# Transformer block with state-space and pooling mixer, gated convolution FFN, embedding gate

A Trainium2 kernel in Tile, and a series of changes to it. Each change is traced through the code, then its result is given.

The kernel runs one block over 256 tokens of width 2048, with weights streamed from DRAM mostly through three `raw` slots and split by ScalarE and VectorE into a high F32R part and a low remainder. TensorE forms the large products from three F32R products, high by high, high by low and low by high, mostly in PSUM tiles of tag `main`, while smaller steps use the two banks of tag `misc`. Activations and intermediate panels live in 13 SBUF pages of tag `pg` and three half pages of tag `mid`. Small jobs such as `pool_mix`, `seg`, `cb`, `weigh` and `mix` wait in the list `work` and are traced by `aside()` between the steps of the projections. Tile derives the semaphores from the accesses and hands out the slots of each tag in the order of first writes, and `issue_after` adds order on a queue where the code asks for it.

## The inputs

The reference program's inputs, by name, type and shape:

~~~text
x: float32 [1, 256, 2048]
p: float32 [1, 1, 256, 256]
mix_norm_pre: float32 [1, 2048]
mix_norm_post: float32 [1, 2048]
w_in: float32 [1, 2048, 3616]
ssd_conv_w: float32 [1, 5, 1536]
ssd_conv_b: float32 [1, 1536]
ssd_dt_bias: float32 [1, 2, 16]
ssd_a_log: float32 [1, 2, 16]
ssd_d: float32 [1, 16]
ssd_norm: float32 [1, 1024]
pool_w: float32 [1, 4, 256, 256]
pool_scale: float32 [1, 1024]
w_out: float32 [1, 2048, 2048]
ffn_norm_pre: float32 [1, 2048]
ffn_norm_post: float32 [1, 2048]
w_ffn_up: float32 [1, 2048, 11264]
ffn_conv_w: float32 [1, 3, 5632]
ffn_conv_b: float32 [1, 5632]
w_ffn_down: float32 [1, 5632, 2048]
ple_norm_pre: float32 [1, 2048]
w_ple_gate: float32 [1, 2048, 2048]
w_ple: float32 [1, 256, 2048]
ple_norm_post: float32 [1, 2048]
~~~

## The kernel

This version passes the check below. Parts that the changes do not touch are left out, as marked.

~~~python
from contextlib import ExitStack, contextmanager, nullcontext
import numpy as np
import concourse.bacc as bacc
import concourse.bass as bass
import concourse.tile as tile
from concourse import mybir
from concourse.bass_utils import run_bass_kernel_spmd
from concourse.masks import make_identity
F32 = mybir.dt.float32
F32R = mybir.dt.float32r
AF = mybir.ActivationFunctionType
ALU = mybir.AluOpType
ORDERED = (mybir.EngineType.Activation, mybir.EngineType.DVE, mybir.EngineType.SP)
P = 128
L = 256
D = 2048
NK = D // P
DSSD = 1024
H = 16
DFF = 5632
NF = DFF // P
NPIECES = DFF // 32
DPLE = 256
WINDOWS = (2, 4, 8, 16)
EPS = 1e-6
NAMES = [
    "x", "p", "mix_norm_pre", "mix_norm_post", "w_in", "ssd_conv_w", "ssd_conv_b", "ssd_dt_bias",
    "ssd_a_log", "ssd_d", "ssd_norm", "pool_w", "pool_scale", "w_out", "ffn_norm_pre",
    "ffn_norm_post", "w_ffn_up", "ffn_conv_w", "ffn_conv_b", "w_ffn_down", "ple_norm_pre",
    "w_ple_gate", "w_ple", "ple_norm_post",
]
V_MIX, V_SCW, V_SCB, V_SN, V_PS, V_FN = 0, 16, 76, 88, 96, 104
V_FCW, V_PN, V_FCB, V_N = 120, 252, 268, 312
def pool_matrix():
    m = np.zeros((len(WINDOWS), L, L), np.float32)
    for gi, k in enumerate(WINDOWS):
        for t in range(L):
            lo, hi = max(t - k // 2, 0), min(t + (k - k // 2), L)
            m[gi, lo:hi, t] = np.float32(1.0) / np.float32(hi - lo)
            m[gi, t, t] -= 1.0
    return m
def build(nc, a, out):
    x = a["x"][0]
    w_dtu, w_xbc, w_z, w_out, w_up = a["w_dtu"], a["w_xbc"], a["w_z"], a["w_out_"], a["w_up"]
    w_down, w_gate, w_ple = a["w_down"], a["w_gate"], a["w_ple_"]
    out = out[0]
    with tile.TileContext(nc) as tc, \
            tc.tile_pool(name="const", bufs=1) as cp, \
            tc.tile_pool(name="weights", bufs=1) as wp, \
            tc.tile_pool(name="pages", bufs=1) as gp, \
            tc.tile_pool(name="small", bufs=1) as sp, \
            tc.tile_pool(name="dram", bufs=1, space=bass.MemoryType.DRAM) as dp, \
            ExitStack() as early, \
            tc.tile_pool(name="pmain", bufs=6, space=bass.MemoryType.PSUM) as pm, \
            tc.tile_pool(name="pmisc", bufs=2, space=bass.MemoryType.PSUM) as pc:
        def ins(r):
            return getattr(r, "ins", r)
        def page(name, dtype=F32):
            return gp.tile([P, 2048], dtype, tag="pg", bufs=13, name=name)
        def mid(name, dtype=F32):
            return gp.tile([P, 1024], dtype, tag="mid", bufs=3, name=name)
        def tiny(name, n=2):
            return sp.tile([P, n], F32, tag="tiny", bufs=40, name=name)
        def main(name):
            return [pm.tile([P, 512], F32, tag="main", name=f"{name}_{i}") for i in range(2)]
        def misc(name):
            return pc.tile([P, 512], F32, tag="misc", name=name)
        def mm(o, lhsT, rhs, start, stop):
            last["pe"] = ins(nc.tensor.matmul(o, lhsT, rhs, start=start, stop=stop, skip_group_check=True))
        ep = early.enter_context(tc.tile_pool(name="early", bufs=1))
        mhalf = cp.tile([P, 4], F32, name="mhalf")
        nc.gpsimd.memset(mhalf, -0.5)
        ident = cp.tile([P, P], F32, name="ident")
        make_identity(nc, ident)
        r0 = wp.tile([P, 2048], F32, tag="raw", bufs=3, name="dtur0")
        for n in range(2):
            first = ins(nc.scalar.dma_start(r0[:, n * 352:(n + 1) * 352], w_dtu[0][:, n * 352:(n + 1) * 352]))
        with tc.issue_after(first):
            nc.scalar.activation(tiny("tables", 1), mhalf[:, 0:1], AF.Exp)
        acc, acc2 = [main(f"dtu{t}") for t in range(2)], main("dtu2")
        warm = acc2[1]
        for i in range(16):
            nc.tensor.transpose(warm[:, :P], ident, ident)
        xt = [ep.tile([P, V_SCW + L], F32, name="xt0")] + [page(f"xt{i}") for i in (1, 2)]
        vt = cp.tile([P, V_N - V_SCW], F32, name="vt")
        small = ep.tile([P, 89 + 512], F32, name="small")
        last, sums_ = {}, {}
        def load(dst, src, ahead=False):
            with tc.issue_after(last["dma"]) if last and not ahead else nullcontext():
                return ins(nc.sync.dma_start(dst, src))
        def x_part(k):
            return xt[0][:, V_SCW:] if k == 0 else xt[1 + k // 9][:, (k - 1) % 8 * L:((k - 1) % 8 + 1) * L]
        def xload(k0, k1):
            c = ((k0 - 1) % 8) * L
            last["dma"] = load(xt[1 + k0 // 9][:, c:c + (k1 - k0) * L],
                               a["x_cols"][:, V_SCW + k0 * L:V_SCW + k1 * L])
        last["dma"] = load(xt[0], a["x_cols"][:, :V_SCW + L])
        dtb, alog, dsk = small[:, :32], small[:, 32:64], small[:, 64:80]
        mask = small[:, 80:592].rearrange("p (m f) -> p m f", m=4)
        low, among, four = small[:64, 592:593], small[:64, 593:597], small[:64, 597:601]
        def vec(i):
            return xt[0][:, i:i + 1] if i < V_SCW else vt[:, i - V_SCW:i - V_SCW + 1]
        spare, ready = {}, {}
        def split(name, src, nel, cuts=()):
            if name in ready:
                return ready.pop(name)
            if name in spare:
                hi, lo = spare.pop(name)
            else:
                hi = wp.tile([P, 1056], F32R, tag="whi", bufs=5, name=f"{name}h")
                lo = wp.tile([P, 1056], F32R, tag="wlo", bufs=5, name=f"{name}l")
            for c0, c1 in zip((0, *cuts), (*cuts, nel)):
                s = slice(c0, c1)
                last["act"] = ins(nc.scalar.copy(hi[:, s], src[:, s]))
                last["dve"] = ins(nc.vector.tensor_sub(lo[:, s], src[:, s], hi[:, s].bitcast(F32)))
            return hi, lo
        def raw(name, src=None):
            r = wp.tile([P, 2048], F32, tag="raw", bufs=3, name=name)
            if src is not None:
                last["dma"] = load(r, src, True)
            return r
        class Panel:
            def __init__(self, name, nk=NK):
                self.hi = [page(f"{name}h{i}", F32R) for i in range(0, nk, 8)]
                self.lo = [page(f"{name}l{i}", F32R) for i in range(0, nk, 8)]
            def __call__(self, k):
                s = slice((k % 8) * L, (k % 8 + 1) * L)
                return self.hi[k // 8][:, s], self.lo[k // 8][:, s]
        class Pairs:
            def __init__(self, name):
                self.pages = [page(f"{name}{i}", F32R) for i in range(0, NK, 4)]
            def both(self, k):
                return self.pages[k // 4][:, k % 4 * 512:(k % 4 + 1) * 512]
            def __call__(self, k):
                s = self.both(k)
                return s[:, :L], s[:, L:]
        def put(dst, src, scale):
            hi, lo = dst
            return (ins(nc.scalar.activation(hi, src, AF.Identity, scale=scale)),
                    ins(nc.vector.scalar_tensor_tensor(lo, src, scale, hi.bitcast(F32),
                                                       op0=ALU.mult, op1=ALU.subtract)))
        work = []
        chain = {}
        @contextmanager
        def in_order():
            block = nc.cur_bb.bb.instructions
            seen = {i.name for i in block}
            yield
            for i in block:
                if i.name in seen or i.engine not in ORDERED:
                    continue
                if i.engine in chain:
                    tc.add_manual_dep(i, chain[i.engine].name,
                                      mybir.DependencyInfo(mybir.DependencyClass.NoSync, mybir.DependencyReason.DATA),
                                      reason="in_order")
                chain[i.engine] = i
        def aside():
            for job in (work.pop(0) if work else ()):
                job()
        def columns(acc):
            c = 0
            for o in acc:
                yield o, c
                c += o.shape[-1]
        def block_sums(name, w, c0, k, held):
            pg = []
            def fetch():
                r = page(f"{name}b{c0}_{k}")
                pg.append(r)
                load(r, w[c0 // 1024, k // 2])
            def add():
                add_blocks(pg[0])
                if held:
                    sums_[name, c0, k] = pg[0], True
            def store():
                if not held:
                    t = dp.tile([P, 2048], F32, tag=f"{name}s{c0}_{k}", bufs=1, name=f"{name}s{c0}_{k}")
                    nc.gpsimd.dma_start(t, pg[0])
                    sums_[name, c0, k] = t, False
            return fetch, add, store
        def add_blocks(r):
            v = r.rearrange("p (b c) -> p b c", b=4)
            for i, j in ((1, 0), (0, 3), (3, 1), (2, 3)):
                nc.vector.tensor_add(v[:, i], v[:, i], v[:, j])
        def seven_products(name, stage, w, k0, c0, a_, acc, alt, start, stop):
            if (stage, c0, k0) in sums_:
                r = raw(f"{name}r")
                last["dma"] = load(r[:, 512:], w[c0 // 1024, k0 // 2][:, 512:], True)
                t, held = sums_[stage, c0, k0]
                if not held:
                    t = page(f"{name}t")
                    last["dma"] = load(t, sums_[stage, c0, k0][0], True)
            else:
                r = t = raw(f"{name}r", w[c0 // 1024, k0 // 2])
            b11 = split(f"{name}a", r[:, 512:1024], 512)
            b2 = split(f"{name}b", r[:, 1024:], 1024)
            if r is t:
                add_blocks(r)
            t42 = split(f"{name}d", t[:, 1024:], 1024)
            t31 = split(f"{name}c", t[:, :1024], 1024)
            for x, (wh, wl), c, o, own in (
                    ("a11", b11, 0, alt[0], True), ("a12", b2, 0, acc[0][0], False), ("a22", t42, 0, acc[1][0], False),
                    ("s4", b2, 512, acc[0][1], False), ("s2", t42, 512, alt[3], True), ("s1", t31, 512, alt[1], True),
                    ("s3", t31, 0, alt[2], True)):
                xh, xl = a_[x]
                for q, (xx, ww) in enumerate(((xh, wh), (xh, wl), (xl, wh))):
                    mm(o, xx, ww[:, c:c + 512], own and start and q == 0, own and stop and q == 2)
        def combine(name, acc, alt, cut):
            m = [mid(f"{name}v{i}") for i in range(2)]
            p1, s16, s165, s167 = (m[i // 2][:, i % 2 * 512:(i % 2 + 1) * 512] for i in range(4))
            add, sub = nc.vector.tensor_add, nc.vector.tensor_sub
            nc.scalar.copy(p1, alt[0])
            sub(s16, p1, alt[3])
            add(acc[0][0], acc[0][0], p1)
# ... lines 215 to 224 left out
            sub(acc[1][1], acc[1][1], s165)
        def token_major(name, w, c0, ks, get, acc, tail=1, fast=(), alt=None, sums=None, at=()):
            group, nu = [], len(ks) // 2
            for u in range(nu):
# ... lines 229 to 231 left out
                if u in fast:
# ... lines 233 to 235 left out
                    continue
                r = None if f"{name}{k0}_0" in ready else raw(f"{name}r{k0}", w[c0 // 1024, k0 // 2])
                for j in range(2):
                    group.append((k0 + j, *split(f"{name}{k0}_{j}", r and r[:, j * 1024:(j + 1) * 1024], 1024)))
                if nu - tail <= u < nu - 1:
                    continue
                order = [(t, o, g, q) for t in range(2) for o in columns(acc[t]) for g in group for q in range(3)] \
                    if u == nu - 1 or u - 1 in fast[-1:] else \
                    [(t, o, g, q) for g in group for t in range(2) for q in range(3) for o in columns(acc[t])]
                for t, (o, c), (k, wh, wl), q in order:
                    xh, xl = (v[:, t * P:(t + 1) * P] for v in get(k))
                    xx, ww = ((xh, wh), (xh, wl), (xl, wh))[q]
                    c = (c + 512 * (k + 1)) % 1024
                    mm(o, xx, ww[:, c:c + o.shape[-1]], k == ks[0] and q == 0, k == ks[-1] and q == 2)
                if u - 1 in fast[-1:]:
                    combine(name, acc, alt, nu - tail == u + 1 and tail > 1)
                group = []
                aside()
            if nu in at:
                at[nu]()
        def feature_major(name, w, get, acc):
            for u in range(4):
                r = raw(f"{name}r{u}", w[u])
                for j in range(2):
                    wh, wl = split(f"{name}{u}_{j}", r[:, j * 1024:(j + 1) * 1024], 1024)
                    for kk in range(2):
                        k = 4 * u + 2 * j + kk
# ... lines 263 to 269 left out
        def feature_pairs(n, part, get, acc):
            wh, wl = part
            for kk in range(4):
                k = 4 * n + kk
                for f in range(2):
                    s = slice(kk * 256 + f * P, kk * 256 + (f + 1) * P)
                    mm(acc[f], wh[:, s], get.both(k), k == 0, False)
                    mm(acc[f][:, L:], wl[:, s], get(k)[0], False, k == NK - 1)
        def total(o, acc):
            for f in range(2):
                nc.scalar.copy(o[:, f * L:(f + 1) * L], acc[f][:, L:])
                nc.vector.tensor_add(o[:, f * L:(f + 1) * L], o[:, f * L:(f + 1) * L], acc[f][:, :L])
        def rms(name, parts, scale, n=1):
            base = EPS
            for i, q in enumerate(parts):
                m = tiny(f"{name}m{i}", n)
                nc.gpsimd.tensor_scalar(m, q, scale, base, op0=ALU.mult, op1=ALU.add)
                base = m
            r = tiny(f"{name}r", n)
            nc.gpsimd.tensor_tensor(r, m, mhalf[:, :n], op=ALU.pow)
            return r
        def panel_part(name, pan, src, vcol, k0, k1):
            first = None
            for k in range(k0, k1, 2):
# ... lines 294 to 301 left out
            return first
        def row_rstd(name, src):
            r = []
            for t in range(2):
                q = tiny(f"{name}q{t}", 1)
                junk = page(f"{name}j{t}")
                nc.scalar.activation(junk, src[t], AF.Square, accum_out=q)
                r.append(rms(f"{name}{t}", [q], 1.0 / D))
            return r
        def along_tokens(name, r):
            rb = sp.tile([P, L], F32, tag="rb", bufs=1, name=name)
            ps = misc(f"{name}p")
            for t in range(2):
                w = mid(f"{name}w{t}")
                nc.vector.tensor_copy(w[:, :P], r[t][:, 0:1].to_broadcast([P, P]))
                mm(ps[:, t * P:(t + 1) * P], w[:, :P], ident, True, True)
            nc.vector.tensor_copy(rb, ps[:, :L])
            return rb
        def times_rows(name, acc, rb):
            o = mid(name)
            for i in range(2):
                nc.vector.tensor_tensor(o[:, i * 512:(i + 1) * 512].rearrange("p (f t) -> p f t", f=2),
                                        acc[i].rearrange("p (f t) -> p f t", f=2),
                                        rb.unsqueeze(1).to_broadcast([P, 2, L]), op=ALU.mult)
            return o
# ... lines 327 to 341 left out
        def x_panel(k0, k1):
            for k in range(k0, k1):
                done = put(hn(k), x_part(k), vec(V_MIX + k))
            return done
        front = x_panel(0, 1)
        for u in range(0, NK, 2):
            r = [wp.tile([P, 2048], F32, tag="raw", bufs=3, name=f"dtur{u}") if u else r0, page(f"dtur{u + 1}")]
            for j in range(2):
                k = u + j
                if k == 0:
                    last["dma"] = load(r[0][:, 704:1056], w_dtu[0][:, 704:1056])
                    xload(1, 2)
                    x_panel(1, 2)
                    continue
                for c0, c1 in ((0, 704), (704, 1056)) if k == 1 else ((0, 1056),):
                    last["dma"] = load(r[j][:, c0:c1], w_dtu[k][:, c0:c1])
                if k == 1:
                    xload(2, 4)
                elif k in (3, 5, 7):
                    xload(*{3: (4, 9), 5: (9, 13), 7: (13, 16)}[k])
                elif k == 4:
                    load(vt, a["columns"][:, :V_N - V_SCW])
                elif k == 6:
                    load(small, a["columns"][:, V_N - V_SCW:])
            if u:
                x_panel(u, u + 2)
            for j in range(2):
                k = u + j
                with tc.issue_after(front[0]), tc.issue_after(front[1]):
                    wh, wl = split(f"dtu{k}", r[j][:, :1056], 1056, ((352, 704), (704,))[k] if k < 2 else ())
                if k == 8:
                    half = last["act"], last["dve"]
                def part(t, q, ns=range(3)):
                    xh, xl = (v[:, t * P:(t + 1) * P] for v in hn(k))
                    xx, ww = ((xh, wh), (xh, wl), (xl, wh))[q]
                    for n in ns:
                        o = acc2[t][:, :352] if n == 2 else acc[t][n][:, :352]
                        mm(o, xx, ww[:, n * 352:(n + 1) * 352], k == 0 and q == 0, k == NK - 1 and q == 2)
                for a_ in ([(t, q, (n,)) for n in range(3) for q in (0, 2, 1) for t in range(2)] if k == 0 else
                           [(t, q) for t in range(2) for q in range(3)]):
                    part(*a_)
        with tc.issue_after(half[0]), tc.issue_after(half[1]):
            xs_ = [page(f"x{t}") for t in range(2)]
            for t in range(2):
                load(xs_[t], x[t * P:(t + 1) * P, :])
            rx = row_rstd("rx", xs_)
            seg_w = page("seg_w", F32R)
# ... lines 389 to 393 left out
            for a_ in range(4):
                nc.scalar.activation(seg_w[:32, a_], four[:32].unsqueeze(2).to_broadcast([32, 4, P]), AF.Copy,
                                     scale=-1.0)
                nc.scalar.copy(seg_x[32:64, a_], among[32:].unsqueeze(2).to_broadcast([32, 4, P]))
            aneg = ep.tile([P, 32], F32, name="aneg")
            nc.scalar.activation(aneg, alog, AF.Exp)
            nc.gpsimd.tensor_scalar(aneg, aneg, -1.0, None, op0=ALU.mult)
            pt = page("pt")[:, :512].rearrange("p (k t) -> p k t", k=2)
            load(pt, a["p_t"])
            pth = cp.tile([P, 2, L], F32R, name="pth")
            ptl = cp.tile([P, 2, L], F32R, name="ptl")
            nc.scalar.copy(pth, pt)
            nc.vector.tensor_sub(ptl, pt, pth.bitcast(F32))
        pmat = page("pmat")
        load(pmat, a["pool_matrix"])
        poolw = page("poolw")
        load(poolw, a["pool_w_"])
        dt = ep.tile([P, 2, 32], F32, name="dt")
        ut = page("u")
        for t in range(2):
            nc.vector.scalar_tensor_tensor(dt[:, t, :], acc[t][0][:, :32], rx[t], dtb, op0=ALU.mult, op1=ALU.add)
            nc.scalar.activation(ut[:, t * 1024:t * 1024 + 320], acc[t][0][:, 32:352], AF.Identity, scale=rx[t])
            nc.vector.tensor_scalar(ut[:, t * 1024 + 320:t * 1024 + 672], acc[t][1][:, :352], rx[t], None,
                                    op0=ALU.mult)
            nc.scalar.activation(ut[:, t * 1024 + 672:(t + 1) * 1024], acc2[t][:, :352], AF.Identity, scale=rx[t])
        rxb = along_tokens("rxb", rx)
        dtf = dt.rearrange("p t h -> p (t h)")
        e1, e2, e3 = (ep.tile([P, 64], F32, name=f"sp{i}") for i in range(3))
        nc.vector.tensor_scalar(e1, dtf, -1.0, None, op0=ALU.mult)
        nc.vector.tensor_tensor(e1, e1, dtf, op=ALU.min)
        nc.scalar.activation(e1, e1, AF.Exp)
        nc.vector.tensor_scalar(e2, e1, 2.0, None, op0=ALU.add)
        nc.vector.reciprocal(e2, e2)
        nc.vector.tensor_mul(e1, e1, e2)
        nc.vector.tensor_mul(e2, e1, e1)
        nc.vector.tensor_scalar(e3, e2, 1.0 / 15.0, None, op0=ALU.mult)
        for c in (13, 11, 9, 7, 5, 3):
            nc.vector.scalar_tensor_tensor(e3, e3, 1.0 / c, e2, op0=ALU.add, op1=ALU.mult)
        nc.vector.scalar_tensor_tensor(e3, e3, 1.0, e1, op0=ALU.add, op1=ALU.mult)
        nc.vector.tensor_scalar(e3, e3, 2.0, None, op0=ALU.mult)
        nc.vector.scalar_tensor_tensor(dtf, dtf, 0.0, e3, op0=ALU.max, op1=ALU.add)
        da = ep.tile([P, 2, 32], F32, name="da")
        da4 = ep.tile([P, 2, 2, 4, H], F32, name="da4")
        nc.vector.tensor_tensor(da, dt, aneg.unsqueeze(1).to_broadcast([P, 2, 32]), op=ALU.mult)
        for d in range(2):
            nc.vector.tensor_scalar(da4[:, :, d], da[:, :, d * H:(d + 1) * H].unsqueeze(2).to_broadcast([P, 2, 4, H]),
                                    1.0 - 2.0 * d, None, op0=ALU.mult)
        dec = ep.tile([P, 4, H], F32, name="dec")
        def decays():
            dps = misc("dps")
            for i, (m, t, d) in enumerate(((2, 0, 0), (3, 1, 1), (0, 1, 0), (1, 0, 1))):
                mm(dps[:, i * H:(i + 1) * H], mask[:, m, :], da[:, t, d * H:(d + 1) * H], True, True)
            nc.scalar.activation(dec.rearrange("p a h -> p (a h)"), dps[:, :64], AF.Exp)
            for d in range(2):
                nc.gpsimd.tensor_mul(dec[:, d, :], dec[:, d, :], dt[:, d, d * H:(d + 1) * H])
        ee = [page(f"E{t}") for t in range(2)]
        def seg_sums():
            cps = misc("cps")
            for a_ in range(4):
                mm(cps[:64, a_ * P:(a_ + 1) * P], da4[:, a_ // 2, a_ % 2].rearrange("p r h -> p (r h)"),
                   mask[:, 3 * (a_ % 2), :], True, True)
            hi, c = page("seg_h", F32R)[:64, :512], page("seg_c")[:64, :512]
            nc.scalar.copy(hi, cps[:64, :])
            nc.vector.scalar_tensor_tensor(c, hi.bitcast(F32), low, cps[:64, :], op0=ALU.mult, op1=ALU.add)
            c4 = c.rearrange("p (a l) -> p a l", a=4)
            for i in range(4):
                nc.scalar.activation(seg_x[:32, :, i, :], c4[:32], AF.Copy, scale=among[:32, i:i + 1])
            for i in range(4):
                nc.scalar.activation(seg_w[32:64, :, i, :], c4[32:], AF.Copy, scale=four[32:, i:i + 1])
        def seg(i):
            t, q = divmod(i, 4)
            ps = [misc(f"seg{i}{d}") for d in range(2)]
            for d in range(2):
                mm(ps[d], seg_w[:, 2 * t + d, q], seg_x[:, 2 * t + d].rearrange("p i l -> p (i l)"), True, True)
            e = ee[t][:, q * 512:(q + 1) * 512]
            nc.scalar.copy(e, ps[0])
            nc.vector.tensor_tensor(e, ps[1], e, op=ALU.min)
            nc.scalar.activation(e, e, AF.Exp)
        cat = Panel.__new__(Panel)
        cat.hi, cat.lo = [None, page("cath1", F32R)], [None, page("catl1", F32R)]
        mixt = page("mixt")
        def pool_mix(g):
            ps = misc(f"mx{g}")
            for c in range(2):
                for s, (t0, t1) in enumerate(((0, P + 8), (P - 8, L))):
                    mm(ps[:, c * L + t0:c * L + t1],
                       ut[:, s * 1024 + g * 256 + c * P:s * 1024 + g * 256 + (c + 1) * P],
                       pmat[:, (2 * g + s) * L + t0:(2 * g + s) * L + t1], s == 0, s == 1)
            nc.vector.tensor_copy(mixt[:, g * 512:(g + 1) * 512], ps)
        def pool_map(g):
            ps = misc(f"pw{g}")
            for d in range(2):
                for c in range(2):
                    mm(ps[:, d * L:(d + 1) * L], poolw[:, (2 * g + c) * 256 + d * P:(2 * g + c) * 256 + (d + 1) * P],
                       mixt[:, (2 * g + c) * L:(2 * g + c + 1) * L], c == 0, c == 1)
            for d in range(2):
                put(cat(8 + 2 * g + d), ps[:, d * L:(d + 1) * L], vec(V_PS + 2 * g + d))
        cbm = page("cbm")[:, :1536].rearrange("p (m g s l) -> p m g s l", m=3, g=2, s=2)
        xs = page("xs")
        def cb(cv, g):
            ps = misc(f"cb{g}")
            for s in range(2):
                mm(ps[:, s * L:(s + 1) * L], cv[:, g * L + s * P:g * L + (s + 1) * P],
                   cv[:, (2 + g) * L:(3 + g) * L], True, True)
            for s in range(2):
                dg = ps[:, s * L + s * P:s * L + (s + 1) * P]
                og = ps[:, s * L + (1 - s) * P:s * L + (2 - s) * P]
                for d in range(2):
                    nc.vector.scalar_tensor_tensor(cbm[:, d, g, s, :], dg, 0.25, mask[:, d, :],
                                                   op0=ALU.mult, op1=ALU.mult)
                nc.scalar.activation(cbm[:, 2, g, s, :], og, AF.Copy, scale=0.25)
        def xs_turn(cv, slab):
            for t in range(2):
                ps = misc(f"xt{slab}{t}")
                for f in range(4):
                    nc.tensor.transpose(ps[:, f * P:(f + 1) * P], cv[:, f * L + t * P:f * L + (t + 1) * P], ident)
                nc.scalar.activation(xs[:, t * 1024 + slab * 512:t * 1024 + (slab + 1) * 512], ps, AF.Copy, scale=0.5)
        def xbc(slab):
            acc = main(f"xbc{slab}")
            feature_major(f"xb{slab}", w_xbc[slab], hn, acc)
            sc = times_rows(f"xr{slab}", acc, rxb)
            cv = conv(f"cv{slab}", sc, 5, V_SCW + 4 * slab, 12, V_SCB + 4 * slab)
            th = mid(f"th{slab}")
            nc.scalar.activation(th, cv, AF.Tanh, scale=0.5)
            nc.vector.scalar_tensor_tensor(cv, th, 1.0, cv, op0=ALU.add, op1=ALU.mult)
            return cv
        def weigh(t, g):
            w = mid(f"w{t}{g}")
            for h in range(8):
                nc.scalar.activation(w[:, h * P:(h + 1) * P], cbm[:, 1, g, t, :], AF.Identity,
# ... lines 524 to 530 left out
        def by_head(ap_, n=H):
            return ap_.rearrange("p (h c) -> p h c", h=n)
        def far(t):
            xd[t] = page(f"xd{t}")[:, :1024]
            nc.vector.tensor_tensor(by_head(xd[t]), by_head(xs[:, t * 1024:(t + 1) * 1024]),
                                    dec[:, t, :].unsqueeze(2).to_broadcast([P, H, 64]), op=ALU.mult)
        def skip(t):
            nc.vector.tensor_tensor(by_head(y[:, t * 1024:(t + 1) * 1024]), by_head(xs[:, t * 1024:(t + 1) * 1024]),
                                    dsk.unsqueeze(2).to_broadcast([P, H, 64]), op=ALU.mult)
        def mix(t, g):
            c0 = t * 1024 + g * 512
            s = 1 - t
            po = misc(f"yo{t}{g}")
            with tc.issue_after(last["pe"]):
                mm(po, cbm[:, 2, g, s, :], xd[s][:, g * 512:(g + 1) * 512], True, True)
            tm = mid(f"ym{t}{g}")[:, :512]
            nc.vector.tensor_tensor(by_head(tm, 8), by_head(po, 8),
                                    dec[:, 2 + s, 8 * g:8 * g + 8].unsqueeze(2).to_broadcast([P, 8, 64]), op=ALU.mult)
            nc.vector.tensor_add(y[:, c0:c0 + 512], y[:, c0:c0 + 512], tm)
            pd = misc(f"yd{t}{g}")
            for h in range(8):
                mm(pd[:, h * 64:(h + 1) * 64], ee[t][:, (8 * g + h) * P:(8 * g + h + 1) * P],
                   xs[:, c0 + h * 64:c0 + (h + 1) * 64], True, True)
            nc.vector.tensor_add(y[:, c0:c0 + 512], y[:, c0:c0 + 512], pd)
        def job(f, *args):
            return lambda: f(*args)
        xd = {}
        work.extend([
            [],
            [job(pool_mix, 0), job(pool_mix, 1)],
            [job(pool_mix, 2), job(pool_mix, 3), job(decays), job(seg_sums)],
            [],
        ])
        bc = xbc(2)
        work.extend([
            [job(seg, 0), job(seg, 1), job(pool_map, 0), job(pool_map, 1)],
            [job(cb, bc, 0), job(cb, bc, 1), job(seg, 2), job(seg, 3)],
            [job(seg, 4), job(weigh, 0, 0), job(pool_map, 2)],
            [job(seg, 5), job(pool_map, 3)],
        ])
        xa = xbc(0)
        work.extend([
            [job(seg, 6)],
            [job(seg, 7), job(weigh, 0, 1)],
            [job(xs_turn, xa, 0)],
            [],
        ])
        xb = xbc(1)
        y = page("y")
        work.extend([
            [],
            [],
            [job(weigh, 1, 0)],
            [job(xs_turn, xb, 1), job(weigh, 1, 1)],
            [job(far, 1), job(skip, 0), job(far, 0), job(skip, 1)],
            [job(mix, 0, 0)],
            [job(mix, 0, 1), job(mix, 1, 0)],
            [job(mix, 1, 1)],
        ])
        zacc = [main(f"z{t}") for t in range(2)]
        token_major("z", w_z, 0, list(range(NK)), hn, zacc)
        assert not work
        zt = page("zt")
        rz = [tiny(f"rz{t}", 3) for t in range(2)]
        for t in range(2):
            nc.gpsimd.tensor_scalar(rz[t][:, 0:1], rx[t], 0.5, None, op0=ALU.mult)
            nc.gpsimd.tensor_mul(rz[t][:, 1:2], rz[t][:, 0:1], rz[t][:, 0:1])
            nc.gpsimd.tensor_scalar(rz[t][:, 1:2], rz[t][:, 1:2], 2.0 / DSSD, None, op0=ALU.mult)
            zs = zt[:, t * 1024:(t + 1) * 1024]
            ys = y[:, t * 1024:(t + 1) * 1024]
# ... lines 601 to 608 left out
            r = rms(f"yn{t}", [ss], rz[t][:, 1:2], n=2)
            nc.gpsimd.tensor_scalar(r, r, rz[t][:, 0:1], None, op0=ALU.mult)
            for g in range(2):
                yg = ys[:, g * 512:(g + 1) * 512]
                nc.vector.tensor_scalar(yg, yg, r[:, g:g + 1], None, op0=ALU.mult)
        cat.hi[0], cat.lo[0] = page("cath0", F32R), page("catl0", F32R)
        def y_turn(k):
            ps = misc(f"yt{k}")
            for j in range(2):
                for t in range(2):
                    nc.tensor.transpose(ps[:, (2 * j + t) * P:(2 * j + t + 1) * P],
                                        y[:, t * 1024 + (k + j) * P:t * 1024 + (k + j + 1) * P], ident)
            for j in range(2):
                put(cat(k + j), ps[:, j * L:(j + 1) * L], vec(V_SN + k + j))
        work.extend([[], [], [job(y_turn, 0), job(y_turn, 2)], [job(y_turn, 4), job(y_turn, 6)]])
        def gload(name, src):
            g = cp.tile([P, D], F32, tag="gain", name=name)
            load(g, src.partition_broadcast(P))
            return g
        def pair_sums(name, s, o, a11, a21, a12, a22):
            s1, s2, s3, s4 = (s[:, i * P:(i + 1) * P] for i in range(4))
            nc.vector.tensor_sub(s1, a22, a21)
            nc.vector.tensor_sub(s3, a11, a21)
            nc.vector.tensor_add(s2, s1, a11)
            nc.vector.tensor_sub(s4, a12, s2)
            nc.scalar.copy(o[:, :512], s[:, :512])
            nc.vector.tensor_sub(o[:, 512:], s[:, :512], o[:, :512].bitcast(F32))
            return sums_in(o)
        def sums_in(o):
            return {f"s{i + 1}": (o[:, i * P:(i + 1) * P], o[:, 512 + i * P:512 + (i + 1) * P]) for i in range(4)}
        class Sums:
            def __init__(self, name, pan):
                self.name, self.pan, self.pages, self.got = name, pan, [], {}
# ... lines 642 to 655 left out
        def sublayer(name, w, ks, get, gain, h, vnext, panel=Panel, fast=((), ()), sums=None, at=(), row=None):
            mg = [page(f"{name}m{t}") for t in range(2)]
            sq = [[], []]
            for half in range(2):
# ... lines 660 to 664 left out
                for t in range(2):
                    for n in range(2):
                        q = tiny(f"{name}q{t}{half}{n}", 1)
                        junk = sp.tile([P, 512], F32, tag="junk", bufs=1, name=f"{name}j{t}{half}{n}")
# ... lines 669 to 686 left out
        def ple(half):
            pl = page(f"pl{half}")
            acc = [main(f"ple{half}{t}") for t in range(2)]
            token_major(f"ple{half}", w_ple, half * 1024, [0, 1], lambda k: (pth[:, k, :], ptl[:, k, :]), acc)
            for t in range(2):
                for n in range(2):
                    nc.scalar.activation(pl[:, t * 1024 + n * 512:t * 1024 + (n + 1) * 512], acc[t][n],
                                         AF.Copy, scale=0.5)
            return pl
        early.close()
        lp = early.enter_context(tc.tile_pool(name="late", bufs=1))
# ... lines 698 to 704 left out
        def norms_row():
            rb = sp.tile([P, L], F32, tag="rb", bufs=1, name="rfb")
            ps = misc("rfbp")
            w = sp.tile([P, 512], F32, tag="junk", bufs=1, name="rfbw")
            def spread():
                for t in range(2):
                    nc.vector.tensor_copy(w[:, t * P:(t + 1) * P], rf[t][:, 0:1].to_broadcast([P, P]))
            def turn():
                with tc.issue_after(last["pe"]):
                    for t in range(2):
                        mm(ps[:, t * P:(t + 1) * P], w[:, t * P:(t + 1) * P], ident, True, True)
            def take():
                nc.vector.tensor_copy(rb, ps[:, :L])
                slab["rfb"] = rb
            return spread, turn, take
        h_kept = []
        for t in range(2):
            h_kept.append(dp.tile([P, D], F32, tag=f"h{t}", bufs=1, name=f"h_kept{t}"))
        pl_kept = dp.tile([P, D], F32, tag="pl", bufs=1, name="pl_kept")
# ... lines 724 to 738 left out
        def hid_part(k):
            return hid[k // 8][:, (k % 8) * L:(k % 8 + 2) * L]
        early_hs = {}
        def hid_split(k):
            t = lp.tile([P, 1024], F32R, tag="hs", bufs=2, name=f"hs{k}")
            nc.scalar.copy(t[:, :512], hid_part(k))
            nc.vector.tensor_sub(t[:, 512:], hid_part(k), t[:, :512].bitcast(F32))
            return t
        def first_hs(k):
            early_hs[k] = hid_split(k)
        def hid_sums_of(k, s, o):
            return pair_sums(f"he{k}", s, o, *(hid_part(k)[:, i * P:(i + 1) * P] for i in range(4)))
        def hid_sums_jobs(k):
            o = []
            def make():
                o.append(lp.tile([P, 1024], F32R, tag="hs", bufs=2, name=f"he{k}"))
                hid_sums_of(k, o[0][:, 512:].bitcast(F32), o[0])
            def store():
                kept[k] = dp.tile([P, 1024], F32, tag=f"hsum{k}", bufs=1, name=f"hsum{k}")
                nc.gpsimd.dma_start(kept[k], o[0].bitcast(F32))
            return make, store
# ... lines 760 to 765 left out
        def next_part():
            n = len(parts)
            if n < NPIECES:
                s, v, i = blocks[n // 4]
                name = f"u{'gv'[v]}{s}{i}"
                if n % 2 == 0:
                    slab["raw"] = raw(f"{name}r{n // 2 % 2}", w_up[v, s, i, n // 2 % 2])
                parts.append(split(f"{name}{n // 2 % 2}_{n % 2}", slab["raw"][:, n % 2 * 1024:(n % 2 + 1) * 1024], 1024))
        def gate_out(s, i, acc):
            if i == 0:
                slab[s] = mid(f"gr{s}"), mid(f"fc{s}"), mid(f"ft{s}")
            o = slab[s][0][:, i * 512:(i + 1) * 512]
            total(o, acc)
            if s or i:
                gate_norm(s, i)
        def gate_norm(s, i):
            v = slab[s][0][:, i * 512:(i + 1) * 512].rearrange("p (f t) -> p f t", f=2)
            nc.vector.tensor_tensor(v, v, slab["rfb"].unsqueeze(1).to_broadcast([P, 2, L]), op=ALU.mult)
# ... lines 784 to 792 left out
        def gelu(s, i):
            g = slab[s][1][:, i * 512:(i + 1) * 512]
            nc.scalar.activation(g, g, AF.Gelu_apprx_tanh)
        def value_out(s, i, acc):
            if s % 2 == i == 0:
                hid.append(page(f"hid{s // 2}"))
            c0 = (s % 2) * 1024 + i * 512
            hd = hid[s // 2][:, c0:c0 + 512]
            total(hd, acc)
            nc.vector.tensor_mul(hd, hd, slab[s][1][:, i * 512:(i + 1) * 512])
# ... lines 803 to 829 left out
        def get_hid(k):
            if k % 2 == 0:
                cur["t"] = early_hs.pop(k, None) or hid_split(k)
            o = (k % 2) * L
            return cur["t"][:, o:o + L], cur["t"][:, 512 + o:512 + o + L]
        hcache = {}
        def hid_get(k):
            if k not in hcache:
                hcache.clear()
                k0 = k - k % 2
                hcache[k0], hcache[k0 + 1] = get_hid(k0), get_hid(k0 + 1)
            return hcache[k]
        def hid_sums(k):
            (h1, l1), (h2, l2) = get_hid(k), get_hid(k + 1)
            o = mid(f"hd{k}", F32R)
            if k in kept:
                nc.gpsimd.dma_start(o.bitcast(F32), kept[k])
                d = sums_in(o)
            else:
                d = hid_sums_of(k, sp.tile([P, 512], F32, tag="junk", bufs=1, name=f"hs{k}"), o)
            return dict(d, a11=(h1[:, :P], l1[:, :P]), a12=(h2[:, :P], l2[:, :P]), a22=(h2[:, P:], l2[:, P:]))
        def ple_parts():
            r = raw("ple1r0", w_ple[1, 0])
            for j in range(2):
                ready[f"ple10_{j}"] = split(f"ple10_{j}", r[:, j * 1024:(j + 1) * 1024], 1024)
        def back():
            for t in range(2):
                h[t] = page(f"hb{t}")
                last["dma"] = load(h[t], h_kept[t])
        def first():
            r, hi, lo = page("gtf"), page("gtfh", F32R), page("gtfl", F32R)
            last["dma"] = load(r, w_gate[0, 0])
            for j in range(2):
                c = slice(j * 1024, (j + 1) * 1024)
                spare[f"gt00_{j}"] = hi[:, c], lo[:, c]
                ready[f"gt00_{j}"] = split(f"gt00_{j}", r[:, c], 1024)
# ... lines 866 to 877 left out
        half_up = cp.tile([P, 1], F32, name="half_up")
        nc.gpsimd.memset(half_up, 0.5)
        def rest_of(o):
            base = EPS * D
            for n, q in enumerate(sq[1]):
                m = tiny(f"go1m{n}", 1)
                nc.gpsimd.tensor_scalar(m, q, 1.0, base, op0=ALU.mult, op1=ALU.add)
                base = m
            nc.gpsimd.tensor_tensor(o, m, half_up, op=ALU.pow)
# ... lines 887 to 942 left out
    def cols(*vs):
        return np.concatenate([v.reshape(-1, P).T for v in vs], axis=1)
    def tiles(w, nk, nc):
        k, c = w.shape
        return w.reshape(k // P // nk, nk, P, c // nc, nc).transpose(3, 0, 2, 1, 4).reshape(c // nc, k // P // nk, P, nk * nc)
    def pairs(w):
        r = tiles(w, 2, 1024)
        return np.concatenate([r[..., 512:1024], r[..., :512], r[..., 1024:]], axis=-1)
# ... lines 951 to 971 left out
def masks():
    j = np.arange(P)[:, None]
    l = np.arange(P)[None, :]
    return np.stack([j <= l, j >= l, j > l, j < l]).astype(np.float32)
def head_rows():
    p = np.arange(P)[:, None]
    i = np.arange(4)[None, :]
    return np.concatenate([-((p // 16) % 2), p % 4 == i, -1.0 * (p % 16 // 4 == i)], axis=1).astype(np.float32)
def constants():
    return {"pool_matrix": pool_matrix().reshape(8, P, L).transpose(1, 0, 2).reshape(P, 8 * L)}
def kernel(**inputs):
# ... lines 983 to 990 left out
    aps = {n: nc.dram_tensor(n, v.shape, mybir.dt.from_np(v.dtype), kind="ExternalInput").ap()
           for n, v in arrays.items()}
    out = nc.dram_tensor("out", (1, L, D), F32, kind="ExternalOutput").ap()
# ... lines 994 to 997 left out
~~~

## The check

Each version is built for the chip and then run in the instruction-level simulator with its race detector on. The run must end, and the outputs must be finite and agree with the reference within bounds. A version can fail by a data race (a PSUM bank conflict among them), a semaphore race, a deadlock, NaN or inf, wrong values, a read of memory that it has not written, or a refusal by the build. The simulator fills memory that was never written with NaN and refuses most reads of bytes that still belong to an earlier tile. Tile gives a tile its slot at its first write; tiles of one tag take their slots in the order in which the code first writes them, while other ready work may be reordered; a deadlock over slots is found when the kernel is built.

## Change 1, to the kernel above

~~~diff
--- before.py
+++ after.py
@@ -408,6 +408,11 @@
         load(pmat, a["pool_matrix"])
         poolw = page("poolw")
         load(poolw, a["pool_w_"])
+        pwh, pwl = page("pwh", F32R), page("pwl", F32R)
+        def pool_split(i):
+            c = slice(i * 1024, (i + 1) * 1024)
+            nc.scalar.copy(pwh[:, c], poolw[:, c])
+            nc.vector.tensor_sub(pwl[:, c], poolw[:, c], pwh[:, c].bitcast(F32))
         dt = ep.tile([P, 2, 32], F32, name="dt")
         ut = page("u")
         for t in range(2):
@@ -471,7 +476,7 @@
             nc.scalar.activation(e, e, AF.Exp)
         cat = Panel.__new__(Panel)
         cat.hi, cat.lo = [None, page("cath1", F32R)], [None, page("catl1", F32R)]
-        mixt = page("mixt")
+        mixh, mixl = page("mixh", F32R), page("mixl", F32R)
         def pool_mix(g):
             ps = misc(f"mx{g}")
             for c in range(2):
@@ -479,13 +484,17 @@
                     mm(ps[:, c * L + t0:c * L + t1],
                        ut[:, s * 1024 + g * 256 + c * P:s * 1024 + g * 256 + (c + 1) * P],
                        pmat[:, (2 * g + s) * L + t0:(2 * g + s) * L + t1], s == 0, s == 1)
-            nc.vector.tensor_copy(mixt[:, g * 512:(g + 1) * 512], ps)
+            c = slice(g * 512, (g + 1) * 512)
+            nc.scalar.copy(mixh[:, c], ps)
+            nc.vector.tensor_sub(mixl[:, c], ps, mixh[:, c].bitcast(F32))
         def pool_map(g):
             ps = misc(f"pw{g}")
             for d in range(2):
                 for c in range(2):
-                    mm(ps[:, d * L:(d + 1) * L], poolw[:, (2 * g + c) * 256 + d * P:(2 * g + c) * 256 + (d + 1) * P],
-                       mixt[:, (2 * g + c) * L:(2 * g + c + 1) * L], c == 0, c == 1)
+                    wh, wl = (v[:, (2 * g + c) * 256 + d * P:(2 * g + c) * 256 + (d + 1) * P] for v in (pwh, pwl))
+                    xh, xl = (v[:, (2 * g + c) * L:(2 * g + c + 1) * L] for v in (mixh, mixl))
+                    for q, (ww, xx) in enumerate(((wh, xh), (wh, xl), (wl, xh))):
+                        mm(ps[:, d * L:(d + 1) * L], ww, xx, d == 0 and c == 0 and q == 0, c == 1 and q == 2)
             for d in range(2):
                 put(cat(8 + 2 * g + d), ps[:, d * L:(d + 1) * L], vec(V_PS + 2 * g + d))
         cbm = page("cbm")[:, :1536].rearrange("p (m g s l) -> p m g s l", m=3, g=2, s=2)
@@ -559,7 +568,7 @@
             [],
             [job(pool_mix, 0), job(pool_mix, 1)],
             [job(pool_mix, 2), job(pool_mix, 3), job(decays), job(seg_sums)],
-            [],
+            [job(pool_split, 0), job(pool_split, 1)],
         ])
         bc = xbc(2)
         work.extend([
~~~

The pool map now runs as three F32R products of high and low parts, with `poolw` split by `pool_split` into `pwh` and `pwl`, and `mixt` replaced by `mixh` and `mixl`. Two things are to be checked: whether the 13 slots of tag `pg` can serve the added pages in first-write order, and whether one start flag per `ps` bank leaves both halves correctly summed.

A page takes its slot at its first write. Once `pool_split` has finished with `poolw`, the live pages are four behind `hn` (read until `z`), `seg_w` and `seg_x` (read until `seg(7)`), `mixh`, `mixl`, `pwh` and `pwl`, which makes 10. `seg(0)` then writes `E0`, and `pool_map(0)` writes `cath1` and `catl1`: 13 of 13. The next new page is `cbm`, in `cb(bc, 0)`.

The first pages to come back are the four that `pool_map(3)` reads last, and it is listed two groups after `cb`. Its `ps` is a `misc` tile. `misc` has 2 slots in code order: `cb0`, `cb1`, then `seg20`, with `pw2` and `pw3` further back. `cb0` and `cb1` keep both slots until they are read into `cbm`. So `cbm` waits for `pool_map(3)`, that waits for a `misc` slot, and the slot waits for `cbm`.

The start flag is sound: `ps` is one 2 KiB bank, and by "PSUM — Partial Sum Buffer" of the Trainium skill one start clears the bits of the whole bank, so the `d == 1` half begins by overwriting. The build still cannot place `cbm`.

Verdict: it deadlocks.

Result: the version deadlocked.

~~~text
DeadlockException: Deadlock detected!
Tile cbm_647 (needed by I-1136, InstTensorScalarPtr from kernel.py::511) is waiting for a slot of tag 'pg' of pool 'pages' (bufs=13); all of that tag's slots are held by E0_641, cath1_643, catl1_644, hnh0_118, hnh8_119, hnl0_120, hnl8_121, mixh_645, mixl_646, pwh_594, pwl_595, seg_w_569, seg_x_571.
Tile seg20_1151 (needed by I-1153, InstMatmult from kernel.py::69) is waiting for a slot of tag 'misc' of pool 'pmisc' (bufs=2); all of that tag's slots are held by cb0_1133, cb1_1142.
Tile z4_1h_1758 (needed by I-1760, InstTensorCopy from kernel.py::114) is waiting for a slot of tag 'whi' of pool 'weights' (bufs=5); all of that tag's slots are held by z0_0h_1686, z0_1h_1690, z2_0h_1720, z2_1h_1724, z4_0h_1754.
[cut]
~~~

## Change 2, to the kernel above

~~~diff
--- before.py
+++ after.py
@@ -471,7 +471,8 @@
             nc.scalar.activation(e, e, AF.Exp)
         cat = Panel.__new__(Panel)
         cat.hi, cat.lo = [None, page("cath1", F32R)], [None, page("catl1", F32R)]
-        mixt = page("mixt")
+        mixh, mixl = page("mixh", F32R), page("mixl", F32R)
+        pw = {}
         def pool_mix(g):
             ps = misc(f"mx{g}")
             for c in range(2):
@@ -479,13 +480,21 @@
                     mm(ps[:, c * L + t0:c * L + t1],
                        ut[:, s * 1024 + g * 256 + c * P:s * 1024 + g * 256 + (c + 1) * P],
                        pmat[:, (2 * g + s) * L + t0:(2 * g + s) * L + t1], s == 0, s == 1)
-            nc.vector.tensor_copy(mixt[:, g * 512:(g + 1) * 512], ps)
+            c = slice(g * 512, (g + 1) * 512)
+            nc.scalar.copy(mixh[:, c], ps)
+            nc.vector.tensor_sub(mixl[:, c], ps, mixh[:, c].bitcast(F32))
         def pool_map(g):
             ps = misc(f"pw{g}")
+            o, w = mid(f"pwp{g}", F32R), poolw[:, g * 512:(g + 1) * 512]
+            pw[g] = o[:, :512], o[:, 512:]
+            nc.scalar.copy(pw[g][0], w)
+            nc.vector.tensor_sub(pw[g][1], w, pw[g][0].bitcast(F32))
             for d in range(2):
                 for c in range(2):
-                    mm(ps[:, d * L:(d + 1) * L], poolw[:, (2 * g + c) * 256 + d * P:(2 * g + c) * 256 + (d + 1) * P],
-                       mixt[:, (2 * g + c) * L:(2 * g + c + 1) * L], c == 0, c == 1)
+                    wh, wl = (v[:, c * 256 + d * P:c * 256 + (d + 1) * P] for v in pw[g])
+                    xh, xl = (v[:, (2 * g + c) * L:(2 * g + c + 1) * L] for v in (mixh, mixl))
+                    for q, (ww, xx) in enumerate(((wh, xh), (wh, xl), (wl, xh))):
+                        mm(ps[:, d * L:(d + 1) * L], ww, xx, d == 0 and c == 0 and q == 0, c == 1 and q == 2)
             for d in range(2):
                 put(cat(8 + 2 * g + d), ps[:, d * L:(d + 1) * L], vec(V_PS + 2 * g + d))
         cbm = page("cbm")[:, :1536].rearrange("p (m g s l) -> p m g s l", m=3, g=2, s=2)
~~~

The pool map now runs as three F32R products, with `mixt` replaced by `mixh` and `mixl`, and each `pool_map` call splitting its part of `poolw` into a `mid` tile. Two things are to be checked: whether the single start at `d == 0` lets the `d == 1` half of `ps` begin from overwritten values, and whether the three `mid` slots free up in first-write order.

`ps` is `[P, 512]` in F32, one 2 KiB bank. Only the product with `d == 0 and c == 0 and q == 0` starts. The page "PSUM — Partial Sum Buffer" of the Trainium skill states that a start clears the written bits of the whole bank on the quadrants written, here all four. The first `d == 1` product therefore finds clear bits in columns 256 to 511 and overwrites, and the next five add. Each half holds its six products.

Tag `mid` has three slots. `pwp0` and `pwp1` end with the matmuls of `pool_map` 0 and 1, and `bc` is last read by `cb`. Then come `w00`, `pwp2` and `pwp3`, one slot each; the lines shown that fill them read `cbm` and `poolw`.

That decides tag `pg` as well. Before `seg(4)`, `E0`, `cath1`, `catl1`, four `hn` pages, `mixh`, `mixl`, `poolw`, `seg_w`, `seg_x` and `cbm` fill all 13 slots. The last readers of `poolw` are the splits into `pwp2` and `pwp3`. They need no `misc` slot, so they run while `E1` waits, and `E1` takes the slot of `poolw`.

Verdict: it passes the check.

Result: the version passed the check.

## Change 3, on top of change 2

~~~diff
--- before.py
+++ after.py
@@ -408,6 +408,11 @@
         load(pmat, a["pool_matrix"])
         poolw = page("poolw")
         load(poolw, a["pool_w_"])
+        pwh, pwl = page("pwh", F32R), page("pwl", F32R)
+        def pool_split(i):
+            c = slice(i * 1024, (i + 1) * 1024)
+            nc.scalar.copy(pwh[:, c], poolw[:, c])
+            nc.vector.tensor_sub(pwl[:, c], poolw[:, c], pwh[:, c].bitcast(F32))
         dt = ep.tile([P, 2, 32], F32, name="dt")
         ut = page("u")
         for t in range(2):
@@ -485,13 +490,9 @@
             nc.vector.tensor_sub(mixl[:, c], ps, mixh[:, c].bitcast(F32))
         def pool_map(g):
             ps = misc(f"pw{g}")
-            o, w = mid(f"pwp{g}", F32R), poolw[:, g * 512:(g + 1) * 512]
-            pw[g] = o[:, :512], o[:, 512:]
-            nc.scalar.copy(pw[g][0], w)
-            nc.vector.tensor_sub(pw[g][1], w, pw[g][0].bitcast(F32))
             for d in range(2):
                 for c in range(2):
-                    wh, wl = (v[:, c * 256 + d * P:c * 256 + (d + 1) * P] for v in pw[g])
+                    wh, wl = (v[:, (2 * g + c) * 256 + d * P:(2 * g + c) * 256 + (d + 1) * P] for v in (pwh, pwl))
                     xh, xl = (v[:, (2 * g + c) * L:(2 * g + c + 1) * L] for v in (mixh, mixl))
                     for q, (ww, xx) in enumerate(((wh, xh), (wh, xl), (wl, xh))):
                         mm(ps[:, d * L:(d + 1) * L], ww, xx, d == 0 and c == 0 and q == 0, c == 1 and q == 2)
@@ -568,7 +569,7 @@
             [],
             [job(pool_mix, 0), job(pool_mix, 1)],
             [job(pool_mix, 2), job(pool_mix, 3), job(decays), job(seg_sums)],
-            [],
+            [job(pool_split, 0), job(pool_split, 1)],
         ])
         bc = xbc(2)
         work.extend([
~~~

The split of `poolw` moves out of `pool_map` and its `mid` tiles into `pool_split`, which fills the pages `pwh` and `pwl` in two jobs during `xbc(2)`. Two things are to be checked: whether `pwh` and `pwl` are fully written before any `pool_map` reads them with its new column offsets, and whether tag `pg` has slots for both pages at their first writes.

`pool_split(0)` writes columns 0 to 1023 of `pwh` and `pwl`, and `pool_split(1)` columns 1024 to 2047. `pool_map` reads 128 columns from `(2 * g + c) * 256 + d * P`, which ends at 2048 for `g = 3`. Both split jobs are listed in the first `work.extend` and every `pool_map` in the second, so Tile sees each write ahead of its read and orders them. The first place holds.

For `pg`, count the pages alive at `cb(bc, 0)`: four for `hn`, `seg_w`, `seg_x`, `mixh`, `mixl`, `pwh`, `pwl`, `E0`, `cath1`, `catl1`. That is 13 of 13, and `cbm` is the fourteenth. `seg_w` and `seg_x` are needed until `seg(7)`; `mixh`, `mixl`, `pwh` and `pwl` until the matmuls of `pool_map(3)`.

Those matmuls write a `misc` tile, as does every `seg`. Tag `misc` has 2 slots, taken in code order by `cb0` and `cb1` before `seg20` and `pw2`. Each is released only when its values reach `cbm`. `cbm` needs a page from `pool_map(3)`, `pool_map(3)` needs a bank held by `cb0` or `cb1`, and these need `cbm`: none of the three can proceed.

Verdict: it deadlocks.

Result: the version deadlocked.

~~~text
DeadlockException: Deadlock detected!
Tile cbm_647 (needed by I-1136, InstTensorScalarPtr from kernel.py::512) is waiting for a slot of tag 'pg' of pool 'pages' (bufs=13); all of that tag's slots are held by E0_641, cath1_643, catl1_644, hnh0_118, hnh8_119, hnl0_120, hnl8_121, mixh_645, mixl_646, pwh_594, pwl_595, seg_w_569, seg_x_571.
Tile seg20_1151 (needed by I-1153, InstMatmult from kernel.py::69) is waiting for a slot of tag 'misc' of pool 'pmisc' (bufs=2); all of that tag's slots are held by cb0_1133, cb1_1142.
Tile z4_1h_1758 (needed by I-1760, InstTensorCopy from kernel.py::114) is waiting for a slot of tag 'whi' of pool 'weights' (bufs=5); all of that tag's slots are held by z0_0h_1686, z0_1h_1690, z2_0h_1720, z2_1h_1724, z4_0h_1754.
[cut]
~~~
